# A change to a kernel

A Trainium2 kernel in Tile for eight cores. Each change is traced through the code before it is run; then its result is given, and at the end why.

## The inputs

From the reference program:

~~~python
D_MODEL = 1024
BATCH = 1
SEQ = 2048
DEPTH = 1
CHUNK = 64
LRU_WIDTH = 512
LRU_HEADS = 8
LRU_HEAD_DIM = LRU_WIDTH // LRU_HEADS
LRU_CONV_WIDTH = 4
LRU_C = 8.0
GMLP_WIDTH = 512
GMLP_GROUPS = 4
GMLP_GROUP_DIM = GMLP_WIDTH // GMLP_GROUPS
GMLP_BLOCK = 128
MIX_WIDTH = LRU_WIDTH + GMLP_WIDTH
IN_COLS = 2 * LRU_WIDTH + 2 * GMLP_WIDTH
D_FF = 3 * D_MODEL
FFN_CONV_WIDTH = 3
N_MOD = 6
EPS = 1e-6
kernel_name = "hybrid_rglru_gmlp_convffn_block"
_first_inputs = setup_float32
_narrow_inputs = setup_float32
~~~

The reference program's inputs, by name, type and shape, before any split over the cores:

~~~text
x: bfloat16 [1, 2048, 1024]
c: bfloat16 [1, 1024]
w_ada: bfloat16 [1, 1024, 6144]
b_ada: bfloat16 [1, 6144]
g_mix_pre: bfloat16 [1, 1024]
g_mix_post: bfloat16 [1, 1024]
w_in: bfloat16 [1, 1024, 2048]
conv_w: bfloat16 [1, 4, 512]
conv_b: bfloat16 [1, 512]
w_rgate: bfloat16 [1, 8, 64, 64]
b_rgate: bfloat16 [1, 8, 64]
w_igate: bfloat16 [1, 8, 64, 64]
b_igate: bfloat16 [1, 8, 64]
lru_a: bfloat16 [1, 512]
v_norm_g: bfloat16 [1, 512]
v_norm_b: bfloat16 [1, 512]
w_spatial: bfloat16 [1, 4, 128, 128]
b_spatial: bfloat16 [1, 4, 128]
g_lru_out: bfloat16 [1, 512]
g_gmlp_out: bfloat16 [1, 512]
w_out: bfloat16 [1, 1024, 1024]
g_ffn_pre: bfloat16 [1, 1024]
g_ffn_post: bfloat16 [1, 1024]
w_up: bfloat16 [1, 1024, 6144]
ffn_conv_w: bfloat16 [1, 3, 6144]
ffn_conv_b: bfloat16 [1, 6144]
w_down: bfloat16 [1, 3072, 1024]
~~~

## The kernel

This version passes the check below.

~~~python
import contextlib
from concourse import bass, mybir
from concourse.libnrt import (
    TRN2_NUM_CORES_PER_NODE,
    PhysicalAddress,
    get_dma_mask_from_physical,
    logical_to_physical_core_id,
)
from concourse.masks import make_identity
AF = mybir.ActivationFunctionType
OP = mybir.AluOpType
F32 = mybir.dt.float32
BF = mybir.dt.bfloat16
AX = mybir.AxisListType
ET = mybir.EngineType
EPS = 1e-6
ALL8 = ("core_a", "core_b", "hbm")
EARLY = 9
def input_shard_spec():
    return {"c": (None, ALL8), "w_ada": (None, ALL8, None)}
def kernel(tc, ins, outs):
    nc = tc.nc
    ins = {k: v[:] for k, v in ins.items()}
    out = outs[0][:][0]
    x = ins["x"][0]
    groups = [list(range(8))]
    w_in, w_out, w_up, w_down = (ins[k][0] for k in ("w_in", "w_out", "w_up", "w_down"))
    w_ada = ins["w_ada"][0]
    sync_dep = mybir.DependencyInfo(mybir.DependencyClass.Sync, mybir.DependencyReason.DATA)
    with (
        tc.sbuf_pool(name="const", bufs=1) as cp,
        tc.sbuf_pool(name="ring", bufs=8) as wp,
        tc.sbuf_pool(name="work", bufs=2) as tp,
        tc.psum_pool(name="ps", bufs=8) as pp,
        contextlib.ExitStack() as stack,
        tc.manual_schedule(engines={ET.PE, ET.Activation, ET.DVE, ET.Pool, ET.SP}),
    ):
        mp = stack.enter_context(tc.sbuf_pool(name="mid", bufs=1))
        def ps(shape=(128, 512), dt=F32):
            return pp.tile(list(shape), dt, tag="ps", name="ps")
        def rows(ap):
            return ap.flatten().rearrange("(r p) -> r p", p=128)
        V, A, P, T = nc.vector, nc.scalar, nc.gpsimd, nc.tensor
        flight = []
        def stream(dst, src, after=None):
            d = nc.sync.dma_start(out=dst, in_=src)
            if len(flight) >= 3:
                tc.add_manual_dep(d.ins, flight[-3], sync_dep, reason="bounded queue")
            if after is not None:
                tc.add_manual_dep(d.ins, after, sync_dep, reason="after a send")
            flight.append(d.ins.name)
        def kmaj(w, c0, after=None, nm="wk"):
            t = wp.tile([128, 8, 512], BF, tag="w", name=nm)
            src = w[:, c0 : c0 + 512].rearrange("(k p) c -> p k c", p=128)
            stream(t[:, 0:4, :], src[:, 0:4, :])
            stream(t[:, 4:8, :], src[:, 4:8, :], after)
            return t
        def rmaj(w, r0, after=None, nm="wr"):
            t = wp.tile([128, 4, 1024], BF, tag="w", name=nm)
            src = w[r0 : r0 + 512, :].rearrange("(k p) c -> p k c", p=128)
            stream(t[:, 0:2, :], src[:, 0:2, :])
            stream(t[:, 2:4, :], src[:, 2:4, :], after)
            return t
        ones = cp.tile([128, 512], BF, name="ones")
        V.memset(ones[:], 1.0)
        xb = cp.tile([128, 2, 1024], BF, name="xb")
        xh = mp.tile([4, 1024], BF, name="xh")
        spid = nc.sync.partition_id()
        xq = mp.tile([128, 32], BF, name="xq")
        x_halo_rows = x[bass.ds((spid * 256 + 2044) % 2048, 4), :]
        nc.sync.dma_start(out=xb[:, 1, :], in_=x[bass.ds(spid * 256 + 128, 128), :])
        nc.sync.dma_start(out=xq[:], in_=x_halo_rows.rearrange("r (a b) -> (r a) b", b=32))
        nc.sync.dma_start(out=xb[:, 0, :], in_=x[bass.ds(spid * 256, 128), :])
        nc.sync.dma_start(out=xh[:], in_=x_halo_rows)
        c_t = cp.tile([128, 1], BF, name="c_t")
        A.dma_start(out=c_t[:], in_=ins["c"].rearrange("a p -> p a"))
        ada01 = mp.tile([128, 2048], BF, tag="m4a", name="ada01")
        A.dma_start(out=ada01[:, 0:1024], in_=w_ada[:, 0:1024])
        A.dma_start(out=ada01[:, 1024:2048], in_=w_ada[:, 1024:2048])
        la = cp.tile([128, 4], BF, name="la")
        A.dma_start(out=la[:], in_=ins["lru_a"][0].rearrange("(b p) -> p b", p=128))
        dum = cp.tile([128, 1], F32, name="dum")
        A.activation(dum[:], ones[:, 0:1], AF.Tanh)
        def rowset(names, eng, nm):
            n = sum(k for _, k in names)
            t = mp.tile([n, 128], BF, name=nm)
            off, pos = {}, 0
            for name, k in names:
                eng.dma_start(out=t[pos : pos + k, :], in_=rows(ins[name]))
                off[name] = pos
                pos += k
            return t, off
        pE, offE = rowset(
            [("b_ada", 48), ("g_mix_pre", 8), ("conv_w", 16), ("conv_b", 4), ("b_rgate", 4), ("b_igate", 4)], P, "pE"
        )
        parts, everys = [], []
        for i, n in enumerate((16, 8, 24)):
            parts.append(cp.tile([128, n], F32, name=f"part{i}"))
            everys.append(cp.tile([128, 8, n], F32, name=f"every{i}"))
        class Gather:
            def __init__(self, dst, name):
                self.dst = dst
                self.ctx = tc.collective(replica_groups=groups, shared_outs=[dst], sems=1, stream=name)
                self.cc = self.ctx.__enter__()
            def send(self, src):
                cc = self.cc
                (recv,) = cc.sems
                inc = cc.remote_dma_broadcast_einops(self.dst, src, remote_sem=recv, repeat="R p f -> S p R f")
                cc.wait_inc(recv, inc, acquire=[self.dst])
                self.ctx.__exit__(None, None, None)
        x_mod0 = Gather(everys[0][:], "mod0")
        ident = cp.tile([128, 128], BF, name="ident")
        make_identity(nc, ident[:])
        mhalf = cp.tile([128, 2], F32, name="mhalf")
        V.memset(mhalf[:], -0.5)
        mrow = cp.tile([128, 8], F32, name="mrow")
        V.memset(mrow[:], 1.0)
        V.memset(mrow[:, 0:1], 0.0)
        cA = cp.tile([128, 4, 9], F32, name="cA")
        cH = cp.tile([128, 4, 9], F32, name="cH")
        V.memset(cA[:], 0.0)
        V.memset(cH[:], 0.0)
        hall = cp.tile([128, 9, 16], BF, name="hall")
        V.memset(hall[:, 0, :], 0.0)
        wg = []
        for nm in ("w_rgate", "w_igate"):
            t = cp.tile([128, 4, 128], BF, name="bd_" + nm)
            V.memset(t[:], 0.0)
            wg.append(t)
        blk = mp.tile([128, 4], F32, name="blk")
        V.memset(blk[:], 0.0)
        for r_ in range(4):
            V.memset(blk[r_ * 32 : r_ * 32 + 32, r_ : r_ + 1], 1.0)
        zeros = mp.tile([128, 256], F32, name="zeros")
        V.memset(zeros[:], 0.0)
        vpid = V.partition_id()
        maskrow = mp.tile([128, 259], BF, name="maskrow")
        V.memset(maskrow[:], 1.0)
        V.tensor_copy(out=maskrow[:, 0:3], in_=mrow[:, bass.ds(vpid, 1)].broadcast_to([128, 3]))
        def tiny(nm, n=1, p=128, bufs=2):
            return tp.tile([p, n], F32, tag=nm, name=nm, bufs=bufs)
        def pw(dst, src):
            n = src.shape[-1]
            P.tensor_tensor(out=dst, in0=src, in1=mhalf[: src.shape[0], 0:n], op=OP.pow)
        def keep_busy(n, w=512):
            pw_ = ps()
            for _ in range(n):
                T.matmul(pw_[:, 0:w], lhsT=ones[:, 0:128], rhs=ones[:, 0:w], start=True, stop=True)
        keep_busy(5)
        cth = cp.tile([128, 1], F32, name="cth")
        A.activation(cth[:], c_t[:], AF.Tanh, scale=0.5)
        chalf = cp.tile([128, 1], F32, name="chalf")
        V.tensor_scalar(out=chalf[:], in0=c_t[:], scalar1=0.5, scalar2=None, op0=OP.mult)
        cact = cp.tile([128, 1], BF, name="cact")
        V.scalar_tensor_tensor(out=cact[:], in0=cth[:], scalar=1.0, in1=chalf[:], op0=OP.add, op1=OP.mult)
        def mod_mm(pm, src, b0, b1):
            for b in range(b0, b1):
                T.matmul(pm[:, b : b + 1], lhsT=src[:, b * 128 : (b + 1) * 128], rhs=cact[:], start=True, stop=True)
        pm0 = ps((128, 16))
        mod_mm(pm0, ada01, 0, 8)
        keep_busy(3)
        mod_mm(pm0, ada01, 8, 16)
        keep_busy(1, 256)
        ab = cp.tile([128, 4], F32, name="ab")
        e = cp.tile([128, 4], F32, name="e")
        d = cp.tile([128, 4], F32, name="d")
        s = cp.tile([128, 4], F32, name="s")
        s2 = cp.tile([128, 4], F32, name="s2")
        acc = cp.tile([128, 4], F32, name="acc")
        relu = cp.tile([128, 4], F32, name="relu")
        sp = cp.tile([128, 4], F32, name="sp")
        sp2 = cp.tile([128, 4], F32, name="sp2")
        spm4 = cp.tile([128, 4], F32, name="spm4")
        def softplus():
            yield V.tensor_scalar(out=d[:], in0=e[:], scalar1=2.0, scalar2=None, op0=OP.add)
            yield V.reciprocal(out=d[:], in_=d[:])
            yield V.tensor_tensor(out=s[:], in0=e[:], in1=d[:], op=OP.mult)
            yield V.tensor_tensor(out=s2[:], in0=s[:], in1=s[:], op=OP.mult)
            yield V.tensor_scalar(out=acc[:], in0=s2[:], scalar1=1.0 / 13, scalar2=None, op0=OP.mult)
            for kk in (11, 9, 7, 5, 3):
                yield V.scalar_tensor_tensor(
                    out=acc[:], in0=acc[:], scalar=1.0 / kk, in1=s2[:], op0=OP.add, op1=OP.mult
                )
            yield V.tensor_scalar(
                out=relu[:], in0=la[:], scalar1=-1.0, scalar2=0.0, op0=OP.mult, op1=OP.max
            )
            yield V.scalar_tensor_tensor(out=acc[:], in0=acc[:], scalar=1.0, in1=s[:], op0=OP.add, op1=OP.mult)
            yield V.scalar_tensor_tensor(
                out=sp[:], in0=acc[:], scalar=2.0, in1=relu[:], op0=OP.mult, op1=OP.add
            )
            yield V.tensor_scalar(out=sp2[:], in0=sp[:], scalar1=2.0, scalar2=None, op0=OP.mult)
            yield V.tensor_scalar(out=spm4[:], in0=sp[:], scalar1=-4.0, scalar2=None, op0=OP.mult)
        soft = softplus()
        def step(n):
            for _ in range(n):
                next(soft, None)
        xn = mp.tile([128, 2, 1024], BF, tag="m4b", name="xn")
        scr = tp.tile([128, 1024], BF, tag="scq", name="scq")
        xhs = mp.tile([4, 1024], BF, name="xhs")
        xhq = mp.tile([128, 32], BF, name="xhq")
        sah, sch, rh = tiny("sah"), tiny("sch"), tiny("rh")
        sums = {t: (tiny("sa"), tiny("sb"), tiny("sc"), tiny("r")) for t in (1, 0)}
        rx = {}
        def stat_a(t):
            sa, sb, sc, r = sums[t]
            A.activation(scr[:, 0:512], xb[:, t, 0:512], AF.Square, accum_out=sa[:])
            V.scalar_tensor_tensor(
                out=scr[:, 512:1024], in0=xb[:, t, 512:1024], scalar=1.0, in1=xb[:, t, 512:1024],
                op0=OP.mult, op1=OP.mult, accum_out=sb[:],
            )
        def stat_b(t):
            sa, sb, sc, r = sums[t]
            V.tensor_scalar(out=sc[:], in0=sb[:], scalar1=sa[:], scalar2=1024 * EPS, op0=OP.add, op1=OP.add)
            pw(r[:], sc[:])
            rx[t] = r
        def xnorm(t):
            V.tensor_scalar(
                out=xn[:, t, :], in0=xb[:, t, :], scalar1=rx[t][:], scalar2=32.0, op0=OP.mult, op1=OP.mult
            )
        stat_a(1)
        A.activation(xhq[:], xq[:], AF.Square, accum_out=sah[:])
        pxh = ps((4, 1))
        T.matmul(pxh[:], lhsT=blk[:], rhs=sah[:], start=True, stop=True)
        keep_busy(3)
        stat_b(1)
        p0_copy = V.tensor_copy(out=parts[0][:], in_=pm0[:, 0:16]).ins.name
        V.tensor_scalar(out=sch[0:4], in0=pxh[:], scalar1=1024 * EPS, scalar2=None, op0=OP.add)
        pw(rh[0:4], sch[0:4])
        x_mod0.send(parts[0][:])
        x_mod1 = Gather(everys[1][:], "mod1")
        stat_a(0)
        A.activation(ab[:], la[:], AF.Abs)
        A.activation(e[:], ab[:], AF.Exp, scale=-1.0)
        xnorm(1)
        stat_b(0)
        V.tensor_scalar(out=xhs[:], in0=xh[:], scalar1=rh[0:4], scalar2=32.0, op0=OP.mult, op1=OP.mult)
        step(4)
        xnorm(0)
        cE = cp.tile([128, 84], F32, name="cE")
        ptE = ps((128, 84), BF)
        banks = [ps((128, 3, 260), BF) for _ in range(3)]
        def bank(k, lo, hi):
            return banks[k // 3][:, k % 3, lo:hi]
        def transp(t):
            for k in range(8):
                T.transpose(bank(k, 4 + t * 128, 132 + t * 128), xn[:, t, k * 128 : (k + 1) * 128], ident[:])
        transp(1)
        T.transpose(ptE[:], pE[:], ident[0:84, 0:84])
        A.copy(cE[:], ptE[:])
        for k in range(8):
            T.transpose(bank(k, 0, 4), xhs[:, k * 128 : (k + 1) * 128], ident[0:4, 0:4])
        sh1 = cp.tile([128, 16], F32, name="sh1")
        V.tensor_reduce(out=sh1[:], in_=everys[0][:].rearrange("p r f -> p f r"), axis=AX.X, op=OP.add)
        def colE(name, i=0, n=1):
            return cE[:, offE[name] + i : offE[name] + i + n]
        transp(0)
        dconv = mp.tile([128, 4, 4, 128], BF, name="dconv")
        def diag(b, eng):
            for k in range(4):
                w = colE("conv_w", 4 * k + b)
                if eng is V:
                    V.tensor_scalar(out=dconv[:, b, k, :], in0=ident[:], scalar1=w, scalar2=None, op0=OP.mult)
                else:
                    A.activation(dconv[:, b, k, :], ident[:], AF.Copy, scale=w)
        S1 = cp.tile([128, 8], F32, name="S1")
        step(1)
        V.tensor_tensor(out=sh1[:], in0=sh1[:], in1=colE("b_ada", 0, 16), op=OP.add)
        step(1)
        V.scalar_tensor_tensor(
            out=S1[:], in0=sh1[:, 8:16], scalar=1.0, in1=colE("g_mix_pre", 0, 8), op0=OP.add, op1=OP.mult
        )
        hT = mp.tile([128, 8, 288], BF, name="hT")
        def modulate(eng, dst, src, k, S, sh):
            if eng is V:
                V.tensor_scalar(
                    out=dst, in0=src, scalar1=S[:, k : k + 1], scalar2=sh[:, k : k + 1], op0=OP.mult, op1=OP.add
                )
            else:
                A.activation(dst, src, AF.Identity, scale=S[:, k : k + 1], bias=sh[:, k : k + 1])
        KORD = (0, 3, 1, 2, 4, 5, 6, 7)
        for k in KORD:
            modulate(A if k // 3 == 1 else V, hT[:, k, 28:288], bank(k, 0, 260), k, S1, sh1)
            step(k // 3 != 1)
        step(20)
        diag(0, A)
        diag(1, A)
        diag(2, V)
        win = {}
        t = wp.tile([128, 8, 512], BF, tag="w", name="win0")
        src0 = w_in[:, 0:512].rearrange("(k p) c -> p k c", p=128)
        stream(t[:, 0:4, :], src0[:, 0:4, :])
        stream(t[:, 4:6, :], src0[:, 4:6, :], p0_copy)
        stream(t[:, 6:8, :], src0[:, 6:8, :])
        win[0] = t
        for i, nm in enumerate(("w_rgate", "w_igate")):
            wv = ins[nm][0].rearrange("(b two) i j -> two i b j", two=2)
            for h in range(2):
                nc.sync.dma_start(out=wg[i][h * 64 : h * 64 + 64, :, h * 64 : h * 64 + 64], in_=wv[h])
        ada2 = mp.tile([128, 1024], BF, name="ada2")
        stream(ada2[:], w_ada[:, 2048:3072])
        win[3] = kmaj(w_in, 1536, None, "win3")
        win[2] = kmaj(w_in, 1024, None, "win2")
        win[1] = kmaj(w_in, 512, None, "win1")
        wout = {}
        wout[0] = rmaj(w_out, 0, None, "wout0")
        wsp = mp.tile([128, 4, 128], BF, name="wsp")
        P.dma_start(out=wsp[:], in_=ins["w_spatial"][0].rearrange("g i j -> i g j"))
        vnb = mp.tile([128, 512], BF, name="vnb")
        P.dma_start(out=vnb[:], in_=ins["v_norm_b"].broadcast_to([128, 512]))
        bsp = mp.tile([1, 512], BF, name="bsp")
        P.dma_start(out=bsp[:], in_=ins["b_spatial"].rearrange("a g i -> a (g i)"))
        pL, offL = rowset(
            [("g_mix_post", 8), ("g_ffn_pre", 8), ("g_ffn_post", 8), ("g_lru_out", 4), ("g_gmlp_out", 4),
             ("v_norm_g", 4)], P, "pL",
        )
        pb = mp.tile([96, 128], BF, name="pb")
        pc = mp.tile([96, 128], BF, name="pc")
        fcw = rows(ins["ffn_conv_w"])
        P.dma_start(out=pb[:], in_=fcw[0:96, :])
        P.dma_start(out=pc[0:48, :], in_=fcw[96:144, :])
        P.dma_start(out=pc[48:96, :], in_=rows(ins["ffn_conv_b"]))
        av = mp.tile([128, 4, 256], F32, name="av")
        qv = mp.tile([128, 4, 256], F32, name="qv")
        hl = mp.tile([128, 4, 256], F32, name="hl")
        Ac = mp.tile([128, 4, 256], F32, name="Ac")
        carry = cp.tile([128, 2, 4], F32, name="carry")
        pz, zbs, pxs, xcbs, pgs, tis = {}, {}, {}, {}, {}, {}
        def z_mm(b, lo=0, hi=8):
            if lo == 0:
                pz[b] = ps((128, 259))
            for k in KORD[lo:hi]:
                T.matmul(
                    pz[b][:], lhsT=win[0][:, k, b * 128 : (b + 1) * 128], rhs=hT[:, k, 29:288],
                    start=(k == 0), stop=(k == 7),
                )
        def z_out(b):
            zbs[b] = tp.tile([128, 259], BF, tag="zb", name="zb", bufs=3)
            V.tensor_tensor(out=zbs[b][:], in0=pz[b][:], in1=maskrow[:], op=OP.mult)
        def conv_mm(b):
            pxs[b] = ps((128, 256))
            for k in range(4):
                T.matmul(
                    pxs[b][:], lhsT=dconv[:, b, k, :], rhs=zbs[b][:, k : k + 256], start=(k == 0), stop=(k == 3)
                )
        def conv_out(b):
            xcbs[b] = tp.tile([128, 256], BF, tag="xcb", name="xcb", bufs=4)
            V.tensor_scalar(out=xcbs[b][:], in0=pxs[b][:], scalar1=colE("conv_b", b), scalar2=None, op0=OP.add)
        def gates_mm(b):
            pgs[b] = ps((128, 2, 256))
            for i in range(2):
                row = offE[("b_rgate", "b_igate")[i]] + b
                T.matmul(
                    pgs[b][:, i, :], lhsT=pE[:], rhs=ident[0:84, row : row + 1].broadcast_to([84, 256]),
                    start=True, stop=False,
                )
                T.matmul(pgs[b][:, i, :], lhsT=wg[i][:, b, :], rhs=xcbs[b][:], start=False, stop=True)
        def gate_act(b):
            tri = tp.tile([128, 2, 256], F32, tag="tri", name="tri")
            A.activation(tri[:], pgs[b][:], AF.Tanh, scale=0.5)
            A.activation(av[:, b, :], tri[:, 0, :], AF.Exp, scale=spm4[:, b : b + 1], bias=spm4[:, b : b + 1])
            A.activation(qv[:, b, :], tri[:, 0, :], AF.Tanh, scale=sp2[:, b : b + 1], bias=sp2[:, b : b + 1])
            tis[b] = tri
        def gate_in(b):
            ti = tis[b][:, 1, :]
            P.tensor_tensor(out=ti, in0=ti, in1=xcbs[b][:], op=OP.mult)
            P.tensor_tensor(out=hl[:, b, :], in0=ti, in1=xcbs[b][:], op=OP.add)
        def gate_vec(b):
            V.scalar_tensor_tensor(
                out=hl[:, b, :], in0=av[:, b, :], scalar=1.0, in1=hl[:, b, :], op0=OP.add, op1=OP.mult
            )
        def decay_scan(b):
            V.tensor_tensor_scan(
                out=Ac[:, b, :], data0=av[:, b, :], data1=zeros[:], initial=1.0, op0=OP.mult, op1=OP.add
            )
        uT = mp.tile([128, 2, 4, 128], BF, name="uT")
        gT = mp.tile([128, 2, 4, 128], BF, name="gT")
        vn = mp.tile([128, 2, 512], BF, name="vn")
        pv, pu, pg = {}, {}, {}
        def v_mm(t, k0=0, k1=8):
            if k0 == 0:
                pv[t] = ps()
            for k in range(k0, k1):
                T.matmul(
                    pv[t][:], lhsT=hT[:, k, 32 + t * 128 : 160 + t * 128], rhs=win[3][:, k, :],
                    start=(k == 0), stop=(k == 7),
                )
        def c_mm(dst, t, w, b0=0, b1=4):
            if b0 == 0:
                dst[t] = ps((128, 4, 128))
            for b in range(b0, b1):
                for k in range(8):
                    T.matmul(
                        dst[t][:, b, :], lhsT=w[:, k, b * 128 : (b + 1) * 128],
                        rhs=hT[:, k, 32 + t * 128 : 160 + t * 128], start=(k == 0), stop=(k == 7),
                    )
        def colL(name, i=0, n=1):
            return cL[:, offL[name] + i : offL[name] + i + n]
        wsT = mp.tile([128, 4, 128], BF, name="wsT")
        Tb = mp.tile([128, 4, 128], F32, name="Tb")
        cL = cp.tile([128, 36], F32, name="cL")
        fcol = cp.tile([128, 192], F32, name="fcol")
        call = cp.tile([128, 8, 8], F32, name="call")
        gcs = {}
        def mod_cols(i, b0, n, name):
            m = cp.tile([128, n], F32, name=name)
            V.tensor_reduce(out=m[:], in_=everys[i][:].rearrange("p r f -> p f r"), axis=AX.X, op=OP.add)
            V.tensor_tensor(out=m[:], in0=m[:], in1=colE("b_ada", b0, n), op=OP.add)
            return m
        def gate_cols(nm, m):
            gcs[nm] = cp.tile([128, 8], BF, name="gc" + nm)
            V.scalar_tensor_tensor(
                out=gcs[nm][:], in0=m, scalar=32.0, in1=colL(nm, 0, 8), op0=OP.mult, op1=OP.mult
            )
        def gate_rows(nm, G):
            for half in range(2):
                pG = ps()
                for k in range(4):
                    kk = half * 4 + k
                    T.matmul(
                        pG[:, k * 128 : (k + 1) * 128], lhsT=gcs[nm][:, kk : kk + 1].broadcast_to([128, 128]),
                        rhs=ident[:], start=True, stop=True,
                    )
                A.copy(G[:, half * 512 : (half + 1) * 512], pG[:])
        z_mm(0, 0, 4)
        z_mm(1, 0, 4)
        z_mm(0, 4, 8)
        z_mm(1, 4, 8)
        z_out(0)
        z_mm(2, 0, 4)
        z_out(1)
        conv_mm(0)
        conv_mm(1)
        conv_out(0)
        z_mm(2, 4, 8)
        conv_out(1)
        gates_mm(0)
        gate_act(0)
        z_out(2)
        gate_in(0)
        gates_mm(1)
        gate_act(1)
        diag(3, V)
        z_mm(3, 0, 4)
        conv_mm(2)
        conv_out(2)
        z_mm(3, 4, 8)
        z_out(3)
        decay_scan(0)
        pm1 = ps((128, 8))
        mod_mm(pm1, ada2, 0, 8)
        V.tensor_copy(out=parts[1][:], in_=pm1[:, 0:8])
        x_mod1.send(parts[1][:])
        x_carry = Gather(call[:], "carry")
        gate_in(1)
        gates_mm(2)
        gate_act(2)
        conv_mm(3)
        conv_out(3)
        v_mm(1, 0, 4)
        gate_in(2)
        gates_mm(3)
        gate_act(3)
        gate_in(3)
        ptA = ps((128, 740), BF)
        T.transpose(ptA[:, 0:36], pL[:], ident[0:36, 0:36])
        T.transpose(ptA[:, 36:132], pb[:], ident[0:96, 0:96])
        T.transpose(ptA[:, 132:228], pc[:], ident[0:96, 0:96])
        for g in range(4):
            T.transpose(ptA[:, 228 + g * 128 : 356 + g * 128], wsp[:, g, :], ident[:])
        v_mm(1, 4, 8)
        gate_vec(0)
        decay_scan(1)
        gate_vec(1)
        decay_scan(2)
        gate_vec(2)
        decay_scan(3)
        gate_vec(3)
        V.tensor_copy(out=carry[:, 0, :], in_=Ac[:, :, 255])
        V.tensor_copy(out=cL[:], in_=ptA[:, 0:36])
        for b0, b1 in ((0, 1), (1, 2), (2, 4)):
            A.activation(qv[:, b0:b1, :], qv[:, b0:b1, :], AF.Sqrt, scale=0.25)
        A.copy(wsT[:].rearrange("p a b -> p (a b)"), ptA[:, 228:740])
        A.copy(fcol[:], ptA[:, 36:228])
        c_mm(pu, 1, win[2])
        def bx(b):
            (P if b > 1 else V).tensor_tensor(out=hl[:, b, :], in0=hl[:, b, :], in1=qv[:, b, :], op=OP.mult)
        def state_scan(b):
            V.tensor_tensor_scan(
                out=hl[:, b, :], data0=av[:, b, :], data1=hl[:, b, :], initial=0.0, op0=OP.mult, op1=OP.add
            )
        md1 = mod_cols(1, 16, 8, "md1")
        gate_cols("g_mix_post", md1[:])
        bx(2)
        bx(3)
        bx(0)
        bx(1)
        P.memset(wsT[64:128, :, 0:64], 0.0)
        for b in range(4):
            state_scan(b)
        h_copy = V.tensor_copy(out=carry[:, 1, :], in_=hl[:, :, 255]).ins.name
        c_mm(pg, 1, win[1])
        pT = ps((128, 4, 128))
        for g in range(4):
            T.matmul(pT[:, g, :], lhsT=vnb[:, g * 128 : (g + 1) * 128], rhs=wsT[:, g, :], start=True, stop=False)
            T.matmul(pT[:, g, :], lhsT=ones[0:1, 0:128], rhs=bsp[:, g * 128 : (g + 1) * 128], start=False, stop=True)
        v_mm(0)
        c_mm(pg, 0, win[1], 0, 2)
        gv, mv, rvs = {}, {}, {}
        def v_gelu(t):
            gv[t] = tp.tile([128, 512], F32, tag="gv", name="gv")
            A.activation(gv[t][:], pv[t][:], AF.Gelu_apprx_tanh)
        def v_stats(t):
            st = tp.tile([128, 6], F32, tag="st", name="st")
            V.bn_stats(out=st[:], in_=gv[t][:])
            yield
            mv[t] = tp.tile([128, 2], F32, tag="mv", name="mv")
            V.bn_aggr(out=mv[t][:], in_=st[:])
            yield
            ve = tiny("ve")
            V.tensor_scalar(out=ve[:], in0=mv[t][:, 1:2], scalar1=EPS, scalar2=None, op0=OP.add)
            rvs[t] = tiny("rv")
            pw(rvs[t][:], ve[:])
            yield
        def v_norm(t):
            V.tensor_scalar(
                out=vn[:, t, :], in0=gv[t][:], scalar1=mv[t][:, 0:1], scalar2=rvs[t][:], op0=OP.subtract, op1=OP.mult
            )
        yb = mp.tile([128, 8, 2, 128], BF, tag="m4b", name="yb")
        ysq = mp.tile([128, 8, 2, 128], BF, tag="m4a", name="ysq")
        hin = cp.tile([128, 4], F32, name="hin")
        sms = {}
        def gmlp_mm(t):
            sms[t] = ps((128, 4, 128))
            for g in range(4):
                T.matmul(
                    sms[t][:, g, :], lhsT=vn[:, t, g * 128 : (g + 1) * 128], rhs=wsT[:, g, :], start=True, stop=True
                )
        def gmlp(t):
            sm = tp.tile([128, 4, 128], BF, tag="h", name="sm")
            for g in range(4):
                V.scalar_tensor_tensor(
                    out=sm[:, g, :], in0=sms[t][:, g, :], scalar=colL("v_norm_g", g), in1=Tb[:, g, :],
                    op0=OP.mult, op1=OP.add,
                )
                if g == 1:
                    yield
            yield
            V.tensor_tensor(out=yb[:, 4:8, t, :], in0=sm[:], in1=uT[:, t], op=OP.mult)
            A.activation(ysq[:, 4:8, t, :], yb[:, 4:8, t, :], AF.Square)
            yield
        def lru_out(t):
            h = tp.tile([128, 4, 128], BF, tag="h", name="h")
            for b in range(4):
                V.scalar_tensor_tensor(
                    out=h[:, b, :], in0=Ac[:, b, t * 128 : t * 128 + 128], scalar=hin[:, b : b + 1],
                    in1=hl[:, b, t * 128 : t * 128 + 128], op0=OP.mult, op1=OP.add,
                )
                if b == 2:
                    yield
            yield
            (V, P)[t == 0].tensor_tensor(out=yb[:, 0:4, t, :], in0=h[:], in1=gT[:, t], op=OP.mult)
            A.activation(ysq[:, 0:4, t, :], yb[:, 0:4, t, :], AF.Square)
            yield
        x_carry.send(carry[:].rearrange("p a b -> p (a b)"))
        x_mod2 = Gather(everys[2][:], "mod2")
        wout[1] = wp.tile([128, 4, 1024], BF, tag="w", name="wout1")
        src1 = w_out[512:1024, :].rearrange("(k p) c -> p k c", p=128)
        stream(wout[1][:, 0:2, :], src1[:, 0:2, :], h_copy)
        stream(wout[1][:, 2:4, :], src1[:, 2:4, :])
        ada35 = wp.tile([128, 3072], BF, tag="w", name="ada35")
        stream(ada35[:], w_ada[:, 3072:6144])
        wup = {}
        for j in range(6):
            for q in range(2):
                wup[j, q] = kmaj(w_up, q * 3072 + j * 512, None, "wup")
        wdn = [rmaj(w_down, j * 512, None, "wdn") for j in range(6)]
        def row_scale(eng, part, b):
            g = colL(("g_lru_out", "g_gmlp_out")[part], b)
            if eng is V:
                V.tensor_scalar(out=wout[part][:, b, :], in0=wout[part][:, b, :], scalar1=g, scalar2=None, op0=OP.mult)
            else:
                A.activation(wout[part][:, b, :], wout[part][:, b, :], AF.Copy, scale=g)
        v_gelu(1)
        list(v_stats(1))
        row_scale(A, 0, 0)
        A.activation(gT[:, 1], pg[1][:], AF.Gelu_apprx_tanh)
        A.activation(uT[:, 1], pu[1][:], AF.Gelu_apprx_tanh)
        row_scale(A, 0, 1)
        row_scale(A, 0, 2)
        A.copy(Tb[:], pT[:])
        G1 = cp.tile([128, 1024], BF, name="G1")
        cS = cp.tile([128, 4, 9], F32, name="cS")
        V.tensor_copy(out=cA[:, :, 1:9], in_=call[:, :, 0:4].rearrange("p r b -> p b r"))
        V.tensor_copy(out=cH[:, :, 1:9], in_=call[:, :, 4:8].rearrange("p r b -> p b r"))
        def fl(t):
            return t[:].rearrange("p b r -> p (b r)")
        V.tensor_tensor_scan(out=fl(cS), data0=fl(cA), data1=fl(cH), initial=0.0, op0=OP.mult, op1=OP.add)
        V.tensor_copy(out=hin[:].unsqueeze(2), in_=cS[:, :, bass.ds(vpid, 1)])
        list(lru_out(1))
        v_norm(1)
        x2 = cp.tile([128, 2, 1024], F32, name="x2")
        xn2 = cp.tile([128, 2, 1024], BF, name="xn2")
        h2T = cp.tile([128, 8, 288], BF, name="h2T")
        wo = {}
        def wo_mm(t, part):
            if t not in wo:
                wo[t] = (ps((128, 2)), {})
            pss, banks_ = wo[t]
            for half in range(2):
                p_ = ps()
                for b in range(4):
                    T.matmul(
                        p_[:], lhsT=yb[:, part * 4 + b, t, :],
                        rhs=wout[part][:, b, half * 512 : half * 512 + 512], start=(b == 0), stop=(b == 3),
                    )
                banks_[part, half] = p_
                if half == 0:
                    for b in range(4):
                        T.matmul(
                            pss[:, part : part + 1], lhsT=ysq[:, part * 4 + b, t, :], rhs=ones[:, 0:1],
                            start=(b == 0), stop=(b == 3),
                        )
        H = (slice(0, 512), slice(512, 1024))
        dgs = {}
        def wo_norm(t, G, p0, p1):
            pss, banks_ = wo[t]
            yo = tp.tile([128, 1024], BF, tag="yob", name="yo")
            yq = tp.tile([128, 1024], BF, tag="yq", name="yq")
            ss = tiny("ss", 2)
            rys = {}
            def ry_of(part):
                ssy, rys[part] = tiny(f"ssy{part}"), tiny(f"ry{part}")
                V.tensor_scalar(
                    out=ssy[:], in0=pss[:, part : part + 1], scalar1=1.0 / 512, scalar2=EPS, op0=OP.mult, op1=OP.add
                )
                pw(rys[part][:], ssy[:])
            ry_of(p0)
            yield
            for half in range(2):
                A.activation(yo[:, H[half]], banks_[p0, half][:], AF.Copy, scale=rys[p0][:])
            yield
            ry_of(p1)
            yield
            for half in range(2):
                V.scalar_tensor_tensor(
                    out=yo[:, H[half]], in0=banks_[p1, half][:], scalar=rys[p1][:], in1=yo[:, H[half]],
                    op0=OP.mult, op1=OP.add,
                )
            yield
            for half in range(2):
                sc_ = tp.tile([128, 512], BF, tag="sc_", name="sc_")
                if half == 0:
                    A.activation(sc_[:], yo[:, H[half]], AF.Square, accum_out=ss[:, half : half + 1])
                else:
                    V.scalar_tensor_tensor(
                        out=sc_[:], in0=yo[:, H[half]], scalar=1.0, in1=yo[:, H[half]], op0=OP.mult, op1=OP.mult,
                        accum_out=ss[:, half : half + 1],
                    )
            yield
            s1, ro = tiny("s1"), tiny("ro")
            V.tensor_scalar(
                out=s1[:], in0=ss[:, 0:1], scalar1=ss[:, 1:2], scalar2=1024 * EPS, op0=OP.add, op1=OP.add
            )
            pw(ro[:], s1[:])
            for half in range(2):
                V.tensor_tensor(out=yq[:, H[half]], in0=yo[:, H[half]], in1=G[:, H[half]], op=OP.mult)
            yield
            ss3 = tiny("ss3", 2)
            scq = tp.tile([128, 1024], BF, tag="scq", name="scq")
            for half in range(2):
                V.scalar_tensor_tensor(
                    out=x2[:, t, H[half]], in0=yq[:, H[half]], scalar=ro[:], in1=xb[:, t, H[half]],
                    op0=OP.mult, op1=OP.add,
                )
            yield
            for half in range(2):
                if half == 0:
                    A.activation(scq[:, H[half]], x2[:, t, H[half]], AF.Square, accum_out=ss3[:, half : half + 1])
                else:
                    V.scalar_tensor_tensor(
                        out=scq[:, H[half]], in0=x2[:, t, H[half]], scalar=1.0, in1=x2[:, t, H[half]],
                        op0=OP.mult, op1=OP.mult, accum_out=ss3[:, half : half + 1],
                    )
            yield
            s3, r2 = tiny("s3"), tiny("r2")
            V.tensor_scalar(
                out=s3[:], in0=ss3[:, 0:1], scalar1=ss3[:, 1:2], scalar2=1024 * EPS, op0=OP.add, op1=OP.add
            )
            pw(r2[:], s3[:])
            for half in range(2):
                A.copy(xn2[:, t, H[half]], x2[:, t, H[half]])
            yield
            dgs[t] = tp.tile([128, 128], BF, tag="dg", name="dg")
            V.tensor_scalar(
                out=dgs[t][:], in0=ident[:], scalar1=r2[:], scalar2=32.0, op0=OP.mult, op1=OP.mult
            )
            yield
        def h2(t):
            for half in range(2):
                bank_ = ps((128, 4, 128))
                for k in range(4):
                    kk = half * 4 + k
                    T.matmul(
                        bank_[:, k, :], lhsT=xn2[:, t, kk * 128 : (kk + 1) * 128], rhs=dgs[t][:], start=True, stop=True
                    )
                for k in range(4):
                    kk = half * 4 + k
                    modulate((V, A)[half], h2T[:, kk, 32 + t * 128 : 160 + t * 128], bank_[:, k, :], kk, S2, sh2)
        gmlp_mm(1)
        row_scale(V, 0, 3)
        gate_rows("g_mix_post", G1)
        wo_mm(1, 0)
        n1 = wo_norm(1, G1, 0, 1)
        v_gelu(0)
        list(gmlp(1))
        next(n1)
        next(n1)
        for b in range(4):
            row_scale(V, 1, b)
        wo_mm(1, 1)
        st0 = v_stats(0)
        next(st0)
        next(n1)
        next(st0)
        lru0 = lru_out(0)
        next(lru0)
        next(st0)
        pm2 = ps((128, 24))
        mod_mm(pm2, ada35, 0, 24)
        c_mm(pg, 0, win[1], 2, 4)
        next(n1)
        next(n1)
        V.tensor_copy(out=parts[2][:], in_=pm2[:, 0:24])
        x_mod2.send(parts[2][:])
        x_halo = Gather(hall[:, 1:9, :], "halo")
        A.activation(gT[:, 0], pg[0][:], AF.Gelu_apprx_tanh)
        c_mm(pu, 0, win[2])
        next(n1)
        next(lru0)
        next(n1)
        next(n1)
        next(lru0, None)
        next(n1)
        A.activation(uT[:, 0], pu[0][:], AF.Gelu_apprx_tanh)
        keep_busy(2)
        wo_mm(0, 0)
        md = mod_cols(2, 24, 24, "md")
        S2 = cp.tile([128, 8], F32, name="S2")
        V.scalar_tensor_tensor(
            out=S2[:], in0=md[:, 8:16], scalar=1.0, in1=colL("g_ffn_pre", 0, 8), op0=OP.add, op1=OP.mult
        )
        sh2 = md[:, 0:8]
        next(n1)
        v_norm(0)
        h2(1)
        gmlp_mm(0)
        gm0 = gmlp(0)
        hs_ = cp.tile([128, 8, 2], BF, name="hs_")
        V.tensor_copy(out=hs_[:], in_=h2T[:, :, 286:288])
        x_halo.send(hs_[:].rearrange("p a b -> p (a b)"))
        list(gm0)
        n0 = wo_norm(0, G1, 0, 1)
        next(n0)
        act = cp.tile([128, 24, 256], BF, name="act")
        ub = cp.tile([128, EARLY, 2, 258], BF, name="ub")
        def up_mm(f, q, c0, n):
            pf = ps((128, n))
            for k in (0, 4, 1, 5, 2, 6, 3, 7):
                T.matmul(
                    pf[:], lhsT=wup[f // 4, q][:, k, (f % 4) * 128 : (f % 4 + 1) * 128],
                    rhs=h2T[:, k, 30 + c0 : 30 + c0 + n], start=(k == 0), stop=(k == 7),
                )
            return pf
        def up_keep(f, c0, n):
            for q in range(2):
                pf = up_mm(f, q, c0, n)
                A.copy(ub[:, f, q, c0 : c0 + n], pf[:])
        def taps(f, srcs, own=None, rest=False):
            halves = []
            for q in range(2):
                fb = q * 24 + f
                u = srcs[q]
                cv = own[q] if own else tp.tile([128, 256], F32, tag=f"cv{q}", name="cv")
                A.activation(
                    cv[:], u[:, 2:258], AF.Identity, scale=fcol[:, 96 + fb : 97 + fb],
                    bias=fcol[:, 144 + fb : 145 + fb],
                )
                co = own[2 + q] if own else tp.tile([128, 256], BF, tag=f"co{q}", name="co")
                def tap(eng, dst, j):
                    w = fcol[:, j * 48 + fb : j * 48 + fb + 1]
                    if eng is V:
                        V.scalar_tensor_tensor(
                            out=dst[:], in0=u[:, j : j + 256], scalar=w, in1=cv[:], op0=OP.mult, op1=OP.add
                        )
                    else:
                        pr = own[5 + j]
                        P.tensor_tensor(out=pr[:], in0=u[:, j : j + 256], in1=w.broadcast_to([128, 256]), op=OP.mult)
                        P.tensor_tensor(out=dst[:], in0=pr[:], in1=cv[:], op=OP.add)
                eng = P if own and q and not rest else V
                tap(eng, cv, 1)
                tap(eng, co, 0)
                halves.append(co)
            def finish():
                ge = own[4] if own else tp.tile([128, 256], BF, tag="ge", name="ge")
                A.activation(ge[:], halves[0][:], AF.Gelu_apprx_tanh)
                (V if rest else P).tensor_tensor(out=act[:, f, :], in0=ge[:], in1=halves[1][:], op=OP.mult)
            return finish
        for f in range(EARLY):
            up_keep(f, 130, 128)
            if f != 1:
                next(n0, None)
            if f == 1:
                wo_mm(0, 1)
            if f == 2:
                next(n0)
                next(n0)
                gate_cols("g_ffn_post", md[:, 16:24])
            if f == EARLY - 2:
                for _ in n0:
                    pass
                h2(0)
                V.tensor_copy(
                    out=h2T[:, :, 30:32],
                    in_=hall[:, bass.ds(vpid, 1), :].rearrange("p r (k c) -> p (r k) c", k=8),
                )
        for f in range(EARLY):
            up_keep(f, 0, 130)
        stack.close()
        lp = stack.enter_context(tc.sbuf_pool(name="late", bufs=1, reuse_waits="tile"))
        PIECES = [[(0, 512), (512, 512)], [(0, 256), (256, 256), (512, 512)]]
        near, mid, far = (0, 1), (3, 4, 5), (2, 6)
        GROUPS = [[(p_, w) for p_ in range(len(PIECES[t])) for w in (near, mid, far)] for t in range(2)]
        GROUPS[1][-1:] = [(2, (2,)), (2, (6,))]
        gats = [
            [lp.tile([128, len(w), PIECES[t][p_][1]], BF, name=f"gat{t}_{k}") for k, (p_, w) in enumerate(GROUPS[t])]
            for t in range(2)
        ]
        fos = [
            [lp.tile([128, n], BF, name=f"fo{t}_{p_}") for p_, (_, n) in enumerate(PIECES[t])] for t in range(2)
        ]
        G2 = lp.tile([128, 1024], BF, name="G2")
        yof = [lp.tile([128, 1024], F32, name=f"yof{t}") for t in range(2)]
        gate_rows("g_ffn_post", G2)
        own_ = [lp.tile([128, 256], d_, name=f"own{i}") for i, d_ in enumerate((F32, F32, BF, BF, BF, F32, F32))]
        pend = None
        kept = list(range(EARLY))
        for i, f in enumerate(range(EARLY, 24)):
            todo = [taps(f, [up_mm(f, q, 0, 258) for q in range(2)])]
            if kept and i % 2 == 0 and i < 11:
                g = kept.pop(0)
                todo.append(taps(g, [ub[:, g, q, :] for q in range(2)], own_))
            for p_ in pend or ():
                p_()
            pend = todo
        for p_ in pend:
            p_()
        def kept_rest():
            for g in kept:
                taps(g, [ub[:, g, q, :] for q in range(2)], own_, True)()
            sq_ = tiny("sq_")
            A.activation(sq_[:], G2[:, 0:1], AF.Square)
            A.activation(sq_[:], sq_[:], AF.Sqrt)
        chunks = [(0, 512), (512, 384), (896, 128)]
        FORD = list(range(EARLY, 24)) + list(range(EARLY))
        LATE = 24 - EARLY
        def down(t):
            pd = [ps((128, n)) for _, n in chunks]
            def mm(i, fs):
                c0, n = chunks[i]
                for f in fs:
                    T.matmul(
                        pd[i][:], lhsT=act[:, f, t * 128 : t * 128 + 128], rhs=wdn[f // 4][:, f % 4, c0 : c0 + n],
                        start=(f == FORD[0]), stop=(f == FORD[-1]),
                    )
            if t == 0:
                for f in FORD[:LATE]:
                    for i in range(3):
                        mm(i, [f])
                kept_rest()
                for f in FORD[LATE:]:
                    for i in range(3):
                        mm(i, [f])
            else:
                for i in range(3):
                    mm(i, FORD)
            return pd
        def final(t, pd, send=None):
            yo = yof[t]
            ss = tiny("ssf", 3)
            for i, (c0, n) in enumerate(chunks):
                sc_ = tp.tile([128, 512], BF, tag="sc_", name="sc_")
                A.activation(sc_[:, 0:n], pd[i][:], AF.Square, accum_out=ss[:, i : i + 1])
                V.tensor_tensor(out=yo[:, c0 : c0 + n], in0=pd[i][:], in1=G2[:, c0 : c0 + n], op=OP.mult)
                if i == 1:
                    sab = tiny("sab")
                    V.tensor_scalar(
                        out=sab[:], in0=ss[:, 0:1], scalar1=ss[:, 1:2], scalar2=1024 * EPS, op0=OP.add, op1=OP.add
                    )
            s1, ro = tiny("s1"), tiny("ro")
            A.activation(s1[:], ss[:, 2:3], AF.Sqrt, bias=sab[:])
            V.reciprocal(out=ro[:], in_=s1[:])
            for p_, (c0, n) in enumerate(PIECES[t]):
                V.scalar_tensor_tensor(
                    out=fos[t][p_][:], in0=yo[:, c0 : c0 + n], scalar=ro[:], in1=x2[:, t, c0 : c0 + n],
                    op0=OP.mult, op1=OP.add,
                )
        def open_gather(t):
            ctx = tc.collective(
                replica_groups=groups, shared_outs=[g_[:] for g_ in gats[t]], sems=len(GROUPS[t]), stream=f"gather{t}"
            )
            return ctx, ctx.__enter__()
        def gather(t, ctx, cc):
            ov = out.rearrange("(r t p) d -> t p r d", r=8, p=128)[t]
            queues = (nc.sync, nc.sync, nc.sync) if t == 0 else (nc.sync, nc.scalar, nc.gpsimd)
            for arm in tc.SwitchCoreId([ET.Pool, ET.SP, ET.Activation][: 2 + t], n=512):
                rank = arm.logical % 8
                if rank == 0:
                    for p_, (c0, n) in enumerate(PIECES[t]):
                        queues[2].dma_start(out=ov[:, 0, c0 : c0 + n], in_=fos[t][p_][:])
                    cc.wait_entry_barrier(synchronizes=[g_[:] for g_ in gats[t]])
                    for (p_, who), g_, sem in zip(GROUPS[t], gats[t], cc.sems):
                        c0, n = PIECES[t][p_]
                        cc.wait_inc(sem, 8 * len(who), acquire=[g_[:]])
                        d_ = 4 if who == far else 1
                        for j, m in ((0, len(who)),):
                            r0 = who[j] + 1
                            queues[who != near].dma_start(
                                out=ov[:, r0 : r0 + (m - 1) * d_ + 1 : d_, c0 : c0 + n], in_=g_[:, j : j + m, :]
                            )
                else:
                    phys0 = logical_to_physical_core_id(
                        (arm.logical - rank) % TRN2_NUM_CORES_PER_NODE, arm.node_id_4, trn_type="TRN2"
                    )
                    mask_ = get_dma_mask_from_physical(arm.pa.phys, phys0)
                    eng = [e_ for e_ in range(16) if mask_ >> e_ & 1]
                    assert len(eng) >= 8
                    pa0 = PhysicalAddress.from_phys(phys0, node_id=arm.node_id_4)
                    for k, (p_, who) in enumerate(GROUPS[t]):
                        if rank - 1 in who:
                            cc.remote_dma(
                                gats[t][k][:, who.index(rank - 1), :], fos[t][p_][:], remote_sem=cc.sems[k],
                                pid=pa0.pnc, routing_id=pa0.rid, dma_engine_mask=sum(1 << e_ for e_ in eng[:8]),
                            )
            ctx.__exit__(None, None, None)
        for t in range(2):
            opened = open_gather(t)
            pd = down(t)
            final(t, pd)
            gather(t, *opened)
~~~

## The check

Each version is built for the chip and then run in the instruction-level simulator with its race detector on. The run must end, and the outputs must be finite and agree with the reference within bounds. A version can fail by a data race, a semaphore race, a deadlock, NaN or inf, wrong values, a read of memory that it has not written, or a refusal by the build. The simulator fills memory that was never written with NaN and refuses most reads of bytes that still belong to an earlier tile. Tile gives a tile its slot at its first write; tiles of one tag take their slots in the order in which the code first writes them, while other ready work may be reordered; a deadlock over slots is found when the kernel is built.

## Change 1, to the kernel above

~~~diff
--- before.py
+++ after.py
@@ -234,7 +234,7 @@
         xnorm(1)
         stat_b(0)
         V.tensor_scalar(out=xhs[:], in0=xh[:], scalar1=rh[0:4], scalar2=32.0, op0=OP.mult, op1=OP.mult)
-        step(4)
+        step(1)
         xnorm(0)
         cE = cp.tile([128, 84], F32, name="cE")
         ptE = ps((128, 84), BF)
@@ -244,9 +244,9 @@
         def transp(t):
             for k in range(8):
                 T.transpose(bank(k, 4 + t * 128, 132 + t * 128), xn[:, t, k * 128 : (k + 1) * 128], ident[:])
-        transp(1)
         T.transpose(ptE[:], pE[:], ident[0:84, 0:84])
         A.copy(cE[:], ptE[:])
+        transp(1)
         for k in range(8):
             T.transpose(bank(k, 0, 4), xhs[:, k * 128 : (k + 1) * 128], ident[0:4, 0:4])
         sh1 = cp.tile([128, 16], F32, name="sh1")
@@ -280,11 +280,10 @@
         KORD = (0, 3, 1, 2, 4, 5, 6, 7)
         for k in KORD:
             modulate(A if k // 3 == 1 else V, hT[:, k, 28:288], bank(k, 0, 260), k, S1, sh1)
-            step(k // 3 != 1)
-        step(20)
         diag(0, A)
-        diag(1, A)
-        diag(2, V)
+        diag(1, V)
+        diag(2, A)
+        diag(3, A)
         win = {}
         t = wp.tile([128, 8, 512], BF, tag="w", name="win0")
         src0 = w_in[:, 0:512].rearrange("(k p) c -> p k c", p=128)
@@ -345,14 +344,18 @@
         def conv_out(b):
             xcbs[b] = tp.tile([128, 256], BF, tag="xcb", name="xcb", bufs=4)
             V.tensor_scalar(out=xcbs[b][:], in0=pxs[b][:], scalar1=colE("conv_b", b), scalar2=None, op0=OP.add)
-        def gates_mm(b):
-            pgs[b] = ps((128, 2, 256))
+        def bias_mm(b, i):
+            if i == 0:
+                pgs[b] = ps((128, 2, 256))
+            row = offE[("b_rgate", "b_igate")[i]] + b
+            T.matmul(
+                pgs[b][:, i, :], lhsT=pE[:], rhs=ident[0:84, row : row + 1].broadcast_to([84, 256]),
+                start=True, stop=False,
+            )
+        def gates_mm(b, biased=False):
             for i in range(2):
-                row = offE[("b_rgate", "b_igate")[i]] + b
-                T.matmul(
-                    pgs[b][:, i, :], lhsT=pE[:], rhs=ident[0:84, row : row + 1].broadcast_to([84, 256]),
-                    start=True, stop=False,
-                )
+                if not biased:
+                    bias_mm(b, i)
                 T.matmul(pgs[b][:, i, :], lhsT=wg[i][:, b, :], rhs=xcbs[b][:], start=False, stop=True)
         def gate_act(b):
             tri = tp.tile([128, 2, 256], F32, tag="tri", name="tri")
@@ -421,46 +424,50 @@
                         rhs=ident[:], start=True, stop=True,
                     )
                 A.copy(G[:, half * 512 : (half + 1) * 512], pG[:])
-        z_mm(0, 0, 4)
-        z_mm(1, 0, 4)
-        z_mm(0, 4, 8)
-        z_mm(1, 4, 8)
+        for k in range(8):
+            z_mm(0, k, k + 1)
+            z_mm(1, k, k + 1)
         z_out(0)
         z_mm(2, 0, 4)
         z_out(1)
+        step(2)
         conv_mm(0)
         conv_mm(1)
+        step(1)
         conv_out(0)
-        z_mm(2, 4, 8)
+        step(1)
+        z_mm(2, 4, 6)
         conv_out(1)
         gates_mm(0)
         gate_act(0)
-        z_out(2)
+        z_mm(2, 6, 8)
+        step(20)
         gate_in(0)
         gates_mm(1)
         gate_act(1)
-        diag(3, V)
+        z_out(2)
         z_mm(3, 0, 4)
         conv_mm(2)
+        z_mm(3, 4, 8)
         conv_out(2)
-        z_mm(3, 4, 8)
         z_out(3)
         decay_scan(0)
+        gates_mm(2)
+        gate_in(1)
+        gate_act(2)
+        conv_mm(3)
+        conv_out(3)
         pm1 = ps((128, 8))
         mod_mm(pm1, ada2, 0, 8)
         V.tensor_copy(out=parts[1][:], in_=pm1[:, 0:8])
         x_mod1.send(parts[1][:])
         x_carry = Gather(call[:], "carry")
-        gate_in(1)
-        gates_mm(2)
-        gate_act(2)
-        conv_mm(3)
-        conv_out(3)
-        v_mm(1, 0, 4)
-        gate_in(2)
+        v_mm(1, 0, 1)
         gates_mm(3)
         gate_act(3)
+        gate_in(2)
         gate_in(3)
+        v_mm(1, 1, 4)
         ptA = ps((128, 740), BF)
         T.transpose(ptA[:, 0:36], pL[:], ident[0:36, 0:36])
         T.transpose(ptA[:, 36:132], pb[:], ident[0:96, 0:96])
~~~

### Trace

1. The hunks, in the diff's order.
 - `step(4)` before `xnorm(0)` becomes `step(1)`: how far the `softplus` generator has advanced (tiles d, s, s2, acc, relu, sp, sp2, spm4, all in `cp`).
 - `transp(1)` moves behind the `ptE` transpose and its `A.copy(cE...)`: `ps` tag, three `banks`, TensorE and ScalarE order.
 - In the modulate loop `step(k // 3 != 1)` goes, and so does `step(20)`. `diag(1)` goes to V, `diag(2)` to A, and `diag(3, A)` is added (`dconv`).
 - `gates_mm` is split into `bias_mm` and `gates_mm(b, biased=False)`: `pgs`.
 - The main sequence is reordered: `z_mm(0)`/`z_mm(1)` one k at a time, `z_mm(2)` in three parts, new `step(2)`, `step(1)`, `step(1)`, `step(20)`, and moved `gate_in`, `gate_act`, `gates_mm`, `pm1`, `v_mm(1)`. Tags `zb`, `xcb`, `tri`, `ps`.

2. The `ptE` move. In the order of first writes, `ptE` now comes before the three `banks`. All four are `ps` tiles. Before them in the tag come the keep_busy banks, `pm0` and `pxh`, whose readers are earlier in the code. `ptE` is read by `A.copy(cE[:], ptE[:])`, which waits for the DMAs filling `pE`; these were issued on the Pool queue long before. `ident` is written by `make_identity` above. Nothing that `pE` needs depends on `transp(1)`, so no cycle forms. `xn[:, 1]` is still written by `xnorm(1)` first. This closes.

3. The diags. `diag(b, A)` runs `A.activation(dconv[:, b, k, :], ident[:], AF.Copy, scale=w)`, with w a `[128, 1]` slice of `cE`, a legal pointer scale. `dconv[:, 3]` is written before `conv_mm(3)`, and the old `diag(3, V)` is gone, so each of the four b values is written exactly once: 0 by A, 1 by V, 2 by A, 3 by A. `cE` is written by the copy above. Closed.

4. The z loops. `for k in range(8): z_mm(0, k, k + 1)`. At k=0, `lo == 0` allocates `pz[0]` and KORD[0] is 0, hence `start=True`. At k=1 the slice is `KORD[1:2]`, that is 3, with neither flag. At k=7 it is 7, with `stop=True`. `pz[1]` goes likewise, in its own `ps` bank, so interleaving the two groups cannot clear one another's written-bits; the Trainium skill's PSUM page confines `first_mm` to the bank that holds the output. `z_mm(2, 0, 4)`, `(2, 4, 6)`, `(2, 6, 8)` cover positions 0 to 7 once, and `z_out(2)` comes after `z_mm(2, 6, 8)`. `z_mm(3, 0, 4)` and `(3, 4, 8)` precede `z_out(3)`. Closed.

5. `gates_mm` with `biased=False` calls `bias_mm(b, 0)`, which allocates `pgs[b]`, then the `wg` matmul on half 0, then `bias_mm(b, 1)` and its matmul on half 1. The instruction order is that of the old body: bias with `start=True`, then accumulate. Half 1's `start=True` clears the bank's bits when half 0 is already finished, and its data stay. Closed.

6. Does each ScalarE read of `spm4` and `sp2` still follow their writers? Count the yields of `softplus`: add, reciprocal, s, s2, first acc make 5. The loop over (11, 9, 7, 5, 3) makes 5, total 10. relu is 11, acc is 12, sp is 13, `sp2` is 14, `spm4` is 15. An instruction is emitted only when `next(soft, None)` reaches its yield, because the calls sit inside the generator.

 The earlier version: 4 + 1 + 1, then `step(k // 3 != 1)` for KORD, where k = 3, 4, 5 give 0 and the other five give 1, total 11, then `step(20)`, which exhausts all 15 before `z_mm`.

 The changed version: `step(1)` gives 1; the two `step(1)` around the `sh1` add give 3; nothing in the modulate loop. In the sequence, `step(2)` after `z_out(1)` gives 5, `step(1)` after `conv_mm(1)` gives 6, `step(1)` after `conv_out(0)` gives 7. Instruction 7 is the second loop trip, kk = 9.

 Next come `z_mm(2, 4, 6)`, `conv_out(1)`, `gates_mm(0)` and `gate_act(0)`. After that come `z_mm(2, 6, 8)` and only then `step(20)`, which emits 8 to 15.

7. So what does `gate_act(0)` read? Its lines are `A.activation(av[:, b, :], tri[:, 0, :], AF.Exp, scale=spm4[:, b : b + 1], bias=spm4[:, b : b + 1])` and `A.activation(qv[:, b, :], ..., scale=sp2[:, b : b + 1], ...)`. When they are traced, 7 of 15 instructions exist. `sp2` (14) and `spm4` (15) have no writer yet in program order. Could another line fill them? The only writers of either name are the two yields in `softplus`; the tiles come from `cp.tile(...)` with no memset.

 Could dependency tracking order the later write first? Tile's tracking goes over the history of accesses in code order, so a read placed before a write becomes at most a write-after-read edge, which holds the writer behind the reader. It cannot turn the reader round. Nor has either tile a slot at that point, since a slot comes with the first write. The read is of memory that nothing in this kernel has written, on every schedule.

8. The remaining places, briefly. `tri` has 2 slots: `gate_act(2)` reuses `tri[0]`, whose reader `gate_in(0)` precedes it. `gate_act(3)` reuses `tri[1]`, and `gate_in(1)` precedes `gate_act(2)`. `gate_in(2)` after `gate_act(3)` reads the other slot. `zb` has 3 slots: `z_out(3)` reuses `zbs[0]`, whose reader `conv_mm(0)` is earlier. `xcb` has 4 slots for 4 tiles. `pv[1]` is allocated at `v_mm(1, 0, 1)` and finished by `v_mm(1, 1, 4)` and `v_mm(1, 4, 8)`, so each k occurs once. `pm1` has its reader directly after it, and the send order of `x_mod1` before `x_carry` is kept. `gate_in(3)` still follows `gate_act(3)`. `decay_scan(0)` reads `av[:, 0]`, written by the `gate_act(0)` just faulted.

9. Weighing. The reordering of PSUM, ring tags and diags closes. The generator count does not: `gate_act(0)` stands ahead of the `step(20)` that would emit `sp2` and `spm4`. This is certain, not dependent on timing. The symptom that meets it first should be the read of unwritten `spm4`; if the read were let through, NaN in `av[:, 0]` would be the next sign, and a refusal by the builder over a tile without a slot is a lesser possibility. The forecast is a failure as a read of memory never written.

Verdict before the run: it reads memory that it has not written, or goes out of bounds (chance of passing: 3 in 100).

### Result

The version read memory that it had not written, or went out of bounds.

~~~text
concourse.bass_interp.WorkerFailure: Worker process crashed during simulation: 1 (exit code 1), 2 (exit code 1), 3 (exit code 1), 4 (exit code 1), 5 (exit code 1), 6 (exit code 1), 7 (exit code 1), 8 (exit code 1)
Worker 1 raised RuntimeError: Attempt to read data for sbuf tensor spm4_224 (id: 44) accessed memory that's uninitialized
(The other workers' errors are in this exception's `raised`, and on stderr.)
~~~

## Trying a fix

Steps 6 and 7 found this fault: `spm4_224` in worker 1's message is the `spm4` tile that `gate_act(0)` reads ahead of `step(20)`. The other workers' messages are cut. Emitting the remaining yields just before that call also supplies `sp2`.

~~~diff
--- before.py
+++ after.py
@@ -440,7 +440,7 @@
         conv_out(1)
         gates_mm(0)
+        step(20)
         gate_act(0)
         z_mm(2, 6, 8)
-        step(20)
         gate_in(0)
         gates_mm(1)
~~~

With 7 yields emitted, `step(20)` now emits 8 to 15 before `gate_act(0)`, so `sp2` and `spm4` have writers ahead of every reader. Their inputs `e` and `la` are written far above, and VectorE waits on nothing later, so no cycle arises. No tile or PSUM bank is added. The remaining risk is a second fault in the reordered gates or sends that the early stop hid; the slot order of `tri`, `zb` and `ps` gives no sign of one. Chance of passing: 93 in 100.

The patched version passed the check.

The pass confirms that `spm4` and `sp2` now have writers ahead of `gate_act(0)`; the patched version was not run on a chip, and no run tested the other hunks alone. The patch cures the fault. VectorE's own order is unchanged, since only ScalarE and TensorE lines stood between the two places. The `Exp` and the second `Tanh` now wait for their scales, which they need anyway. No other place needs mending.

## Why change 1 failed

The deciding rule is that a read is bound only to writes traced before it; a write traced later can at most be held behind the reader. It comes from Tile's tracking of accesses in code order, and the first run bears it out. Before the change, a `step(20)` ahead of `diag(0, A)` had emitted every yield before any gate.

A chip would be harmed (not run): the `Exp` would take whatever bytes lie there as scale and bias for block 0, and the second `Tanh` would do the same with its scale.

The trace in hindsight. Step 6's count and step 7's conclusion that the writers come later decided it; recounted, both hold. The result settles step 9's open doubt: the unwritten read is met first, neither NaN nor a build refusal. That the tile had no slot at that point (step 7) did not stop the build, since the message comes from simulation. The `sp2` read, named beside it, is not in the message. Steps 2 to 5 and 8 are consistent with the pass of the patched version, which keeps those edits.

To carry over. When instructions are emitted by stepping a generator and the step calls or the readers are moved, or the counts cut, count the yields reached before each first reader of what the generator writes.
